# A change to a kernel

A Trainium2 kernel in raw Bass. Each change is traced through the code before it is run; then its result is given, and at the end why.

## The inputs

From the reference program:

~~~python
D_MODEL = 1024
BATCH = 1
SEQ = 256
DEPTH = 1
CHUNK = 64
RWKV_HEAD_DIM = 64
RWKV_WIDTH = D_MODEL
RWKV_HEADS = RWKV_WIDTH // RWKV_HEAD_DIM
CONV_WIDTH = D_MODEL
CONV_KERNEL = 31
DECAY_LORA = D_MODEL // 16
A_LORA = D_MODEL // 16
V_LORA = D_MODEL // 32
G_LORA = D_MODEL // 8
D_FF = -(-8 * D_MODEL // (3 * 256)) * 256
N_IN_COLS = 3 * RWKV_WIDTH + 2 * CONV_WIDTH + 2 * D_MODEL
RMS_EPS = 1e-6
LN_EPS = 1e-5
GN_EPS = 64e-5
DEPTH_2 = 2
N_MIXERS = 2
N_SSD = (DEPTH_2 + 1) // 2
N_FOX = DEPTH_2 // 2
EPS = 1e-6
SSD_EXPAND = 2
SSD_D_INNER = SSD_EXPAND * D_MODEL
SSD_HEAD_DIM = 64
SSD_HEADS = SSD_D_INNER // SSD_HEAD_DIM
SSD_GROUPS = 4
SSD_HPG = SSD_HEADS // SSD_GROUPS
SSD_STATE = 128
SSD_CONV = 4
SSD_CHUNK = 128
SSD_CONV_DIM = SSD_D_INNER + 2 * SSD_GROUPS * SSD_STATE
SSD_IN_DIM = SSD_D_INNER + SSD_CONV_DIM + SSD_HEADS
FOX_HEAD_DIM = 64
FOX_HEADS = D_MODEL // FOX_HEAD_DIM
FOX_D = FOX_HEADS * FOX_HEAD_DIM
FOX_IN_DIM = 4 * FOX_D + FOX_HEADS
def setup_inputs(seed=0):
    out = dict(first_inputs(seed))
    for name, value in second_inputs(seed + 1).items():
        if name != "x":
            out[name + "_2"] = value
    return out
def setup_inputs(seed=0):
    import zlib
    import numpy as np
    out = dict(_drawn_inputs(seed))
    spreads = {}
    factors = {'decay_w1': 4.08,
     'decay_w2': 4.126,
     'k_k': 2.744,
     'gn_b': 8.0,
     'conv_b': 4.208,
     'conv_ln_b': 8.0,
     'mix_norm_g_2': 6.533,
     'ffn_norm_g_2': 8.0,
     'ssd_conv_b_2': 7.052,
     'ssd_d_2': 145.309,
     'ssd_norm_g_2': 8.0,
     'fox_b_f_2': 12.407,
     'fox_q_norm_g_2': 88.845,
     'fox_k_norm_g_2': 34.262,
     'ffn_conv_b_2': 8.0,
     'final_norm_g_2': 22.673}
    for name, (base, spread) in spreads.items():
        noise = np.random.default_rng([zlib.crc32(name.encode()), seed]).standard_normal(out[name].shape)
        drawn = base * np.exp(spread * noise) if base else spread * noise
        out[name] = __import__('jax').numpy.asarray(drawn.astype(out[name].dtype))
    for name, factor in factors.items():
        out[name] = (out[name] * factor).astype(out[name].dtype)
    return out
~~~

## The kernel

This version passes the check below. Parts that the changes do not touch are left out, as marked.

~~~python
import itertools
from contextlib import ExitStack
import concourse.bass as bass
from concourse import mybir
F32 = mybir.dt.float32
F32R = mybir.dt.float32r
ALU = mybir.AluOpType
ACT = mybir.ActivationFunctionType
AX_X = mybir.AxisListType.X
P = 128
T = 256
D = 1024
KC = D // P
# ... lines 14 to 51 left out
def build(nc, a, out):
    ctx = ExitStack()
    with ctx:
# ... lines 55 to 112 left out
        Z_FIRST = list(itertools.accumulate(Z_CHUNK, initial=Z_EARLY))
        DVE_TAPS = (3, 4, 4, 4, 4)
        DVE_EARLY = CONV_TAPS - sum(DVE_TAPS)
        PAIR_BANKS = ((4, 7), (5, 6))
        INV_BANKS = PAIR_BANKS[0]
        LN_SUM, LN_VAR, LN_SCALE = len(DVE_TAPS), len(DVE_TAPS) + 1, len(DVE_TAPS) + 2
        LAB_BLOCK, SUB_BLOCK, SUB_STEPS = 2, 8, (3, 3, 3, 2, 1, 1, 1, 1)
        x_tok = pj[:, 40:48, :].rearrange("p a b -> p (a b)").rearrange("p (c d) -> p c d", c=2)
        par_tok = pj[:, 48:52, :].rearrange("p a b -> p (a b)")[:, 0:par_tiles * P].rearrange("p (t c) -> p t c", c=P)
        tmp2 = sub[:, 0:8, :]
        w2 = pj[:, 8 * V:8 * V + 12, :].rearrange("p a b -> p (a b)")
        LORA = 8
        lora_w, lora_a, lora_g = sub[0:64, LORA, :], sub[64:128, LORA, :], sub[:, LORA + 1, :]
        bk = pj[:, 40:56, :].rearrange("p a b -> p (a b)").rearrange("p (k c j s) -> p k c j s", k=KC, c=NCHUNK, j=2)
        region = pj[:, 72:88, :].rearrange("p a b -> p (a b)")
        side = [slice(64 * q, 64 * q + 64) for q in range(2)]
        quarter = [slice(CHUNK * r, CHUNK * r + CHUNK) for r in range(4)]
        g_buf = [region[side[q], 0:1024].rearrange("p (h n) -> p h n", h=RWKV_HEADS) for q in range(2)]
        uv = [region[side[q], 1024:2048] for q in range(2)]
        inverse = region[:, 2048:3072].rearrange("p (c m h t) -> p c m h t", c=NCHUNK, m=2, h=2)
        keys_scaled = region[:, 3328:3840].rearrange("p (k r) -> p k r", k=KC)
        x_buf = region[:, 3072:3328].rearrange("p (h m v) -> p h m v", h=2, m=2)
        flat_sub = sub[:, :, :].rearrange("p a b -> p (a b)")
        lt = flat_sub[:, 0:1024].rearrange("p (s t) -> p s t", t=CHUNK)
        mt = flat_sub[:, 1024:2048].rearrange("p (s t) -> p s t", t=CHUNK)
        lab_t = flat_sub[:, 2048:2048 + RWKV_HEADS * T // 4]
        BLOCK = CHUNK // 2
        def diagonal(first):
            v = flat_sub[:, first:first + 2 * BLOCK * (CHUNK + 1)].rearrange("p (b x) -> p b x", b=2)
            return v[:, :, 0:BLOCK * CHUNK].rearrange("p b (s t) -> p b s t", t=CHUNK)[:, :, :, 0:BLOCK]
        lt_diag, mt_diag = diagonal(0), diagonal(1024)
        lt_corner, mt_corner = lt[:, 0:BLOCK, BLOCK:CHUNK], mt[:, 0:BLOCK, BLOCK:CHUNK]
        prod_diag = flat_sub[:, 2048:2048 + 2 * BLOCK * BLOCK].rearrange("p (b s t) -> p b s t", b=2, t=BLOCK)
        SLAB = 4
        bk_t = [flat_sub[side[q], 0:1024] for q in range(2)]
        state = flat_sub[:, 2048:2560].rearrange("p (m v) -> p m v", m=KC)
        act_hi = nc.alloc_sbuf_tensor_at("act_hi", [P, FC, T], F32R, offset=arena_base)
        act_lo = nc.alloc_sbuf_tensor_at("act_lo", [P, FC, T], F32R, offset=arena_base + FC * T * 4)
        OUT_FFN = 8
        g_tile = [sub[:, i, :] for i in (0, 1)]
        s_tile = [sub[:, i, :] for i in (2, 3)]
        u_tile = [sub[:, i, :] for i in (4, 5)]
        a_tile = [sub[:, i, :] for i in (6, 7)]
        c_tile = [sub[:, i, :] for i in (8, 9)]
        z_t, xbc, y_ssd = pj[:, 0:16, :], pj[:, 16:40, :], pj[:, 40:56, :]
        x_gain = pj[:, 40:48, :]
        xdt = pj[:, 56:72, :].rearrange("p a b -> p (a b)").rearrange("p (c f) -> p c f", c=2)
        x_hi_plain = nc.alloc_sbuf_tensor_at("x_hi_plain", [P, KC * T], F32, offset=x_hi_base)
        x_lo_plain = nc.alloc_sbuf_tensor_at("x_lo_plain", [P, KC * T], F32, offset=x_hi_base + KC * T * 4)
        xdt_end = x_lo_plain[:, :]
        NATT = 6
        att = [pj[:, t:t + 2, :].rearrange("p a b -> p (a b)").rearrange("p (h l) -> p h l", l=P) for t in (80, 82, 72, 74, 76, 78)]
        cbm = pj[:, 84:88, :].rearrange("p a b -> p (a b)").rearrange("p (c g l) -> p c g l", c=2, g=SSD_GROUPS)
        st_ssd = pj[:, 88:96, :].rearrange("p a b -> p (a b)")
        conv_in = [sub[:, i, :] for i in range(4)]
        dt_z, dt_e, dt, acs = (sub[0:SSD_HEADS, i, :] for i in (8, 9, 10, 11))
        tok_heads = sb("tok_heads", [P, 5, SSD_HEADS])
        da_end = small[:, 0:P]
        eab = y_ssd[:, :, P:T]
        dt_w = pj[:, 90, :].rearrange("p (k n) -> p k n", n=SSD_HEADS)
        acs_exp = small[:, P:T]
        b_tok = x_hi_plain[:, 0:512].rearrange("p (g n) -> p g n", g=SSD_GROUPS)
        skip_diag = [t[:, P * i:P * i + P] for t in (scan_mask, rs) for i in range(2)]
        skip_diag += [x_hi_plain[:, 512 + P * i:512 + P * i + P] for i in range(SSD_Z - 4)]
        yz_hi = nc.alloc_sbuf_tensor_at("yz_hi", [P, SSD_Z, T], F32R, offset=arena_base + 56 * T * 4)
        yz_lo = nc.alloc_sbuf_tensor_at("yz_lo", [P, SSD_Z, T], F32R, offset=arena_base + 16 * T * 4)
        q_t, k_t, v_t, gate_t = (pj[:, 8 * i:8 * i + 8, :] for i in range(4))
        o_fox = v_t
        o_hi, o_lo = act_hi[:, 0:KC, :], act_hi[:, KC:2 * KC, :]
        fox_tmp = pj[:, 32:40, :]
        rstd_tok = sb("rstd_tok", [P, 2])
        o_tok = [pj[:, 32 + 2 * i:34 + 2 * i, :].rearrange("p a b -> p (a b)") for i in range(2)]
        key_bias = [pj[:, 40:48, :].rearrange("p a b -> p (a b)").rearrange("p (h k) -> p h k", k=P),
# ... lines 186 to 191 stand in the diff
        fox_w = pj[:, 73, 0:KC * FOX_HEADS].rearrange("p (k n) -> p k n", n=FOX_HEADS)
        def fox_unit(i):
            q, r = divmod(i, O_GROUP)
            first = 2 * O_GROUP * (q // 2) + 4 * (r // 2) + r % 2
            return q % 2, (first, first + 2), 2 * O_GROUP * q + first % (2 * O_GROUP)
        pj4 = pj[:, :, :].rearrange("p (s k) t -> p s k t", k=KC)
        x_last = pj[:, 48:56, :].rearrange("p a b -> p (a b)").rearrange("p (c d) -> p c d", c=2)
        gain_last = pj[:, 56:60, :].rearrange("p a b -> p (a b)")
        y_tok = pj[:, 60:68, :].rearrange("p a b -> p (a b)").rearrange("p (c d) -> p c d", c=2)
        sq_last = sub[:, 10:12, :].rearrange("p a b -> p (a b)")
        stat_last = pj[:, 68, 0:8].rearrange("p (s c) -> p s c", c=2)
        cum_neg = dt_z
        pb = [ctx.enter_context(nc.psum_tensor(f"pb{i}", [P, 512], F32)) for i in range(8)]
        def u_rows(c, r):
            v = uv[c % 2][CHUNK:2 * CHUNK, :].rearrange("p (m r h v) -> p r m h v", m=2, r=4, h=2)
            return v[:, r].rearrange("p m h v -> p m (h v)")
        def u_out(r):
            return pb[4][quarter[r], 0:T].rearrange("p (m n) -> p m n", m=2)
        acs_dram = nc.dram_tensor("acs_dram", [3, SSD_HEADS, P], F32, kind="Internal").ap()
        sub_in = nc.dram_tensor("sub_in", [P, RWKV_HEADS * T // 4], F32, kind="Internal").ap()
        bonus_dram = nc.dram_tensor("bonus_dram", [RWKV_HEADS, T], F32, kind="Internal").ap()
        cum_dram = nc.dram_tensor("cum_dram", [FOX_HEADS, T], F32, kind="Internal").ap()
        HALF = UNIT_COLS // 2
        halves = (slice(0, HALF), slice(HALF, UNIT_COLS))
        def cols(ap, first):
            v = ap.rearrange("(k p) n -> p k n", p=P)
            return lambda u: [(c, v[:, :, bass.ds(first + UNIT_COLS * u + c.start, HALF)]) for c in halves]
        def gate_up(g, up):
            parts = [w.rearrange("(k p) n -> p k n", p=P) for w in (g, up)]
            return lambda u: [(c, v[:, :, bass.ds(HALF * u, HALF)]) for c, v in zip(halves, parts)]
        def k_split(ap, nkc, parts):
            v = ap.rearrange("(k p) n -> p k n", p=P)
            def source(u):
                k0 = sum(nkc[:u % parts])
                n0 = UNIT_COLS * (u // parts)
                return [(c, v[:, k0:k0 + nkc[u % parts], n0 + c.start:n0 + c.stop]) for c in halves]
            return source
        def k_halves(ap, nkc, parts):
            v = ap.rearrange("(k p) n -> p k n", p=P)
            def source(u):
                k0, nk = sum(nkc[:u % parts]), nkc[u % parts]
                n0 = UNIT_COLS * (u // parts)
                return [(k, v[:, k0 + k.start:k0 + k.stop, n0:n0 + UNIT_COLS]) for k in (slice(0, KC // 2), slice(KC // 2, nk))]
            return source
        w_in = a["w_in"][0]
        down_kc = [8, 7, 7]
        up2, down2 = a["ffn_w_up_2"], a["ffn_w_down_2"]
        L = {}
        order = []
        def layer(name, sources, nkc, **kw):
            L[name] = Layer(name, sources, nkc, **kw)
            order.append(L[name])
        def lora_in(u):
            return [(slice(0, 64), a["decay_w1"][0].rearrange("(k p) n -> p k n", p=P)),
                    (slice(64, 128), a["a_1"][0].rearrange("(k p) n -> p k n", p=P)),
                    (slice(128, 256), a["g_1"][0].rearrange("(k p) n -> p k n", p=P))]
        layer("rk", cols(w_in, 0), [KC] * 4)
        layer("lora_in", lora_in, [KC], dmas=(3, 0))
        layer("v", cols(w_in, 2 * D), [KC] * 2)
        layer("ug", cols(w_in, 3 * D), [KC] * 4)
        layer("z", cols(w_in, 5 * D), [KC] * 4)
        layer("conv_out", cols(a["w_conv_out"][0], 0), [KC] * 2)
        layer("rwkv_out", cols(a["w_rwkv_out"][0], 0), [KC] * 2)
        layer("w_out", cols(a["w_out"][0], 0), [KC] * 2)
        layer("up0", gate_up(a["ffn_w_gate"][0], a["ffn_w_up"][0]), [KC] * 11)
        layer("down0", k_split(a["ffn_w_down"][0], down_kc, 3), down_kc * 2, k_split=3)
        layer("ssd_z", cols(a["ssd_w_in_2"][0], 0), [KC] * 4)
        layer("ssd_xbc", cols(a["ssd_w_in_2"][0], SSD_INNER), [KC] * 6)
        layer("ssd_out", k_split(a["ssd_w_out_2"][0], [8, 8], 2), [8, 8] * 2, k_split=2)
        layer("up1", gate_up(up2[0][:, 0:FF], up2[0][:, FF:2 * FF]), [KC] * 11)
        layer("down1", k_split(down2[0], down_kc, 3), down_kc * 2, k_split=3)
        layer("fox_qk", cols(a["fox_w_in_2"][0], 0), [KC] * 4)
        layer("fox_v", k_halves(a["fox_w_in_2"][0][:, 2 * D:3 * D], [KC], 1), [KC] * 2, by_k=True)
# ... lines 265 to 670 left out
        def _(act):
# ... lines 672 to 1055 left out
            for i in range(16):
# ... lines 1057 to 1066 left out
                if i in STATE_AFTER:
                    state_copy(STATE_AFTER.index(i))
# ... lines 1069 to 1089 left out
                    if ly.k_split == 1 and u + m:
                        norm_tile(n, M_PER_UNIT * u + m - 1)
                    if n > 3 and (u, m) == (len(ly) - 1, 0):
                        log_exp()
                return hook
            act_layer(act, L["ssd_out"], early_tiles(L["ssd_out"], 3), nxt=L["up1"])
            norm_tile(3, KC - 1)
            ffn(1, L["up1"], L["down1"], L["fox_qk"], early_tiles(L["down1"], 4))
            norm_tile(4, KC - 1)
            def head_roots(i, t):
                act.wait_ge(sem("fox_sum"), i + 1)
                if i:
                    act.wait_ge(sem("qk_ready"), i)
                for b in range(4):
                    ins = act.activation(tmp2[:, 2 * b:2 * b + 2, :], pb[4 + b][:, :], ACT.Ln, bias=eps[:, 0:1], scale=1.0 / HEAD)
                    ins.then_inc(sem("fox_root"), 1)
                act.wait_ge(sem("fox_root"), 4 * (i + 1))
                act.activation(tmp2, tmp2, ACT.Exp, scale=-0.5).then_inc(sem("fox_rms"), 1)
            def head_squares(i, t, blocks):
                act.wait_ge(sem("evac_done"), blocks + BANKS)
                if i:
                    act.wait_ge(sem("fox_sum"), i)
                act.activation(fox_tmp, t, ACT.Square).then_inc(sem("fox_sq"), 1)
            def q_norm(u, m):
                if (u, m) == (2, 0):
                    head_squares(0, q_t, L["fox_qk"].evac0 + KC)
                if (u, m) == (2, 1):
                    log_exp()
                    act.wait_ge(sem("abs_ready"), 2)
                    link(act.activation(dt_e[0:FOX_HEADS, :], dt_e[0:FOX_HEADS, :], ACT.Exp, scale=-1.0))
                    act.activation(dt_e[0:FOX_HEADS, :], dt_e[0:FOX_HEADS, :], ACT.Ln, bias=1.0).then_inc(sem("log_ready"), 1)
                if (u, m) == (3, 0):
                    head_roots(0, q_t)
            act_layer(act, L["fox_qk"], q_norm, begin=lambda: norm_root(4), nxt=L["fox_v"])
            def k_norm(u, m):
                if (u, m) == (0, 0):
                    head_squares(1, k_t, L["fox_qk"].evac1)
                if (u, m) == (0, 3):
                    head_roots(1, k_t)
            act_layer(act, L["fox_v"], k_norm, nxt=L["fox_g"])
            def o_head(k):
                act.wait_ge(sem("o_ready"), 2 * (k // O_GROUP + 1))
                act.activation(o_hi[:, k, :], o_fox[:, k, :], ACT.Copy).then_inc(sem("x_hi_ready"), 1)
            def fox_head(j):
                if j < KC:
                    act_head(act, L["fox_g"], j // M_PER_UNIT, j // M_PER_UNIT, j % M_PER_UNIT)
                else:
                    act_head(act, L["fox_out"], 0, 0, j - KC)
            def gate_sigmoid(g):
                act.wait_ge(sem("evac_done"), L["fox_g"].evac0 + BANKS + O_GROUP * (g + 1))
                t = gate_t[:, O_GROUP * g:O_GROUP * (g + 1), :]
                act.activation(t, t, ACT.Sigmoid).then_inc(sem("fox_gate"), 1)
            for i in range(FOX_UNITS + 2):
                if i < FOX_UNITS:
                    (qc, heads, c), s = fox_unit(i), i % NS
                    n = (qc + 1) * P
                    act.wait_ge(sem("max_ready"), i + 1)
                    for h in range(2):
                        x = c + 2 * h
                        ins = act.activation(sc[s][:, h, 0:n], sc[s][:, h, 0:n], ACT.Exp, bias=fox_stat[:, 0, x:x + 1],
                                             accum_out=fox_stat[:, 1, x:x + 1])
                        if h:
                            ins.then_inc(sem("exp_ready"), 1)
                        else:
                            go(ins)
                if i >= 2:
                    j = i - 2
                    n, s = 2 * (j // O_GROUP % 2 + 1) * P, j % NS
                    act.wait_ge(sem("turned"), j + 1)
                    if j >= NS:
                        act.wait_ge(sem("pv_done"), j - NS + 1)
                    act.activation(pt[s][:, 0:n], pb[2 + j % 2][:, 0:n], ACT.Copy).then_inc(sem("pt_ready"), 1)
                if i % 2 == 0 and i // 2 + LOOKAHEAD < KC + LOOKAHEAD:
# ... lines 1163 to 1171 stand in the diff
            ffn(2, L["up2"], L["down2"], down_hook=down2_hook)
            for c in range(2):
                if c:
                    act.wait_ge(sem("sq_ready"), 6 * KC + 3)
                row_squares(1, c)
                act.wait_ge(sem("row_bias"), 1)
                act.wait_ge(sem("sq_ready"), 6 * KC + 3 + c)
                link(act.activation(stat_last[:, 3, c:c + 1], stat_last[:, 1, c:c + 1], ACT.Ln, scale=1.0 / D, bias=stat_last[:, 2, c:c + 1]))
                act.activation(stat_last[:, 3, c:c + 1], stat_last[:, 3, c:c + 1], ACT.Exp, scale=-0.5).then_inc(sem("rstd_ready"), 1)
                act.wait_ge(sem("rstd_ready"), RSTD_NORM[5] + c + 1)
                act.wait_ge(sem("row_gained"), 3 + c)
                y = y_tok[:, c, UNIT_COLS:D]
                act.activation(y, y, ACT.Copy, scale=stat_last[:, 3, c:c + 1]).then_inc(sem("y_tok_ready1"), 1)
        @block.vector
        def _(dve):
            ch = Chain(dve, "dve_chain")
            go, sync, link = ch.go, ch.sync, ch.link
            stt, tt, ts = dve.scalar_tensor_tensor, dve.tensor_tensor, dve.tensor_scalar
            def low(n, k):
                name, o = NORMS[n]
                dve.wait_ge(sem("x_hi_ready"), X_BASE[n] + k + 1)
                stt(x_lo[:, k, :], x_res[:, k, :], par_col(name, o + k), x_hi[:, k, :].bitcast(F32),
                    ALU.mult, ALU.subtract).then_inc(sem("x_lo_ready"), 1)
            def add_square(before, k):
                if k > 1:
                    dve.wait_ge(sem("sq_acc"), before + k - 1)
                tt(sub[:, 0, :], sub[:, 0, :], sub[:, k, :], ALU.add).then_inc(sem("sq_acc"), 1)
            def norm_scale(n):
                dve.wait_ge(sem("rstd_ready"), RSTD_NORM[n])
            def scaled(dst):
                def out_block(u, m):
                    j = M_PER_UNIT * u + m
                    o = dst(j) if isinstance(u, int) else pj[:, bass.ds(j + dst(None), 1), :].rearrange("p a b -> p (a b)")
                    tt(o, pb[m][:, 0:T], rstd[:, :], ALU.mult).then_inc(sem("evac_done"), 1)
                return out_block
            for i in range(BANKS):
                dve.nop().then_inc(sem("evac_done"), 1)
            for k in range(KC):
                dve.wait_ge(sem("x_turned"), k // 2 + 1)
                dve.tensor_copy(x_res[:, k, :], pb[3 + k // 2][:, T * (k % 2):T * (k % 2) + T]).then_inc(sem("x_ready"), 1)
            dve.wait_ge(sem("par_turned"), 1)
            dve.tensor_copy(par[:, 0:P], pb[1][:, 0:P]).then_inc(sem("par_copied"), 1)
            dve.wait_ge(sem("par_copied"), 1)
            dve_rest(dve, L["rk"], 0, 0, 0)
            for k in range(KC):
                low(0, k)
            for m in range(1, LOOKAHEAD):
                dve_rest(dve, L["rk"], 0, 0, m)
            def params_in():
                for b in range(-(-(par_tiles - 1) // 4)):
                    dve.wait_ge(sem("par_turned"), b + 2)
                    c0 = P + 512 * b
                    n = min(n_rows - c0, 512)
                    go(dve.tensor_copy(par[:, c0:c0 + n], pb[4 + b][:, 0:n]))
                sync()
                ts(keep[:, 0:3 * KC], par[:, col["mu_rkv"]:col["mu_rkv"] + 3 * KC], -1.0, 1.0, ALU.mult, ALU.add).then_inc(sem("lora_steps"), 1)
                ts(keep[:, 3 * KC:4 * KC], par[:, col["k_a"]:col["k_a"] + KC], -1.0, 1.0, ALU.mult, ALU.add).then_inc(sem("lora_steps"), 1)
            def mix_shift(i, tiles):
                for k in tiles:
                    dve.wait_ge(sem("mix_kept"), KC * (i if i < 2 else 4) + k + 1)
                    o = slot((R, K, V)[i])[:, k, 1:T]
                    stt(o, unmixed[i][:, k, 0:T - 1], par_col("mu_rkv", KC * i + k), o, ALU.mult, ALU.add).then_inc(sem("mixed"), 1)
            def scale_lora(parts):
                s0 = L["lora_in"].u0 % 2
                dve.wait_ge(sem(f"landed{s0}0"), L["lora_in"].landed[0][0])
                dve.wait_ge(sem(L["lora_in"].free[1][0][0]), L["lora_in"].free[1][0][1])
                for i, (c, n) in parts:
                    mu = par[:, col["mu_wag"] + KC * i:col["mu_wag"] + KC * i + KC].unsqueeze(2).broadcast_to([P, KC, n])
                    tt(raw[s0][:, :, HALF + c:HALF + c + n], raw[s0][:, :, c:c + n], mu, ALU.mult).then_inc(sem("lora_steps"), 1)
            def rk_hook(u, m):
                if (u, m) == (1, 0):
                    params_in()
                if u == 2 and m:
# ... lines 1245 to 1726 left out
                return hook
            dve_layer(dve, L["ssd_out"], residual, early_rests(L["ssd_out"], 3), nxt=L["up1"])
            low(3, KC - 1)
            ffn(1, L["up1"], L["down1"], residual, L["fox_qk"], early_rests(L["down1"], 4))
            low(4, KC - 1)
            nh = FOX_HEADS
            def norm_head(i):
                t, g = ((q_t, fox_g[:, 2:3]), (k_t, fox_g[:, 1:2]))[i]
                dve.wait_ge(sem("fox_rms"), i + 1)
                stt(t, t, g, tmp2, ALU.mult, ALU.mult).then_inc(sem("qk_ready"), 1)
            def qk_hook(u, m):
                if (u, m) == (1, 0):
                    gain_in(4)
                    go(ts(fox_g[:, 2:3], fox_g[:, 0:1], HEAD ** -0.5, None, ALU.mult))
                if (u, m) == (1, 3):
                    dve.wait_ge(sem("narrow_done"), 2)
                    dve.wait_ge(sem("rstd_turned"), 1)
                    for c in range(2):
                        go(dve.tensor_copy(rstd_tok[:, c:c + 1], pb[6][:, P * c:P * c + 1]))
                    link(tt(dt_z[0:nh, :], pb[4][0:nh, 0:T], rstd[0:nh, :], ALU.mult))
                    link(ts(dt_z[0:nh, :], dt_z[0:nh, :], heads_col[0:nh, 2:3], None, ALU.add))
                    stt(dt_e[0:nh, :], dt_z[0:nh, :], -1.0, dt_z[0:nh, :], ALU.mult, ALU.max).then_inc(sem("abs_ready"), 1)
                if (u, m) == (2, 3):
                    dve.wait_ge(sem("log_ready"), 2)
                    link(stt(dt[0:nh, :], dt_z[0:nh, :], 0.0, dt_e[0:nh, :], ALU.min, ALU.subtract))
                    link(dve.tensor_tensor_scan(acs[0:nh, 0:P], ones[0:nh, :], dt[0:nh, 0:P], 0.0, ALU.mult, ALU.add))
                    link(dve.tensor_tensor_scan(acs[0:nh, P:T], ones[0:nh, :], dt[0:nh, P:T], acs[0:nh, P - 1:P], ALU.mult, ALU.add))
                    ts(cum_neg[0:nh, :], acs[0:nh, :], -1.0, None, ALU.mult).then_inc(sem("cum_fox"), 1)
                if (u, m) == (3, 2):
                    sync()
                    norm_head(0)
            dve_layer(dve, L["fox_qk"], scaled(lambda j: tile(0, j)), qk_hook, begin=lambda: norm_scale(4), nxt=L["fox_v"])
            ly = L["fox_v"]
            for u in range(len(ly)):
                for m in range(M_PER_UNIT):
                    split_next(dve_rest, dve, ly, L["fox_g"], u, u % 2, m, u == len(ly) - 1)
                    if (u, m) == (1, 0):
                        norm_head(1)
                dve.wait_ge(sem("block_done"), ly.item0 + M_PER_UNIT * (u + 1) + BANKS)
                for c in range(2):
                    ts(v_tok[:, c, UNIT_COLS * u:UNIT_COLS * u + UNIT_COLS], pb[2 * u + c][:, :], rstd_tok[:, c:c + 1], None,
                       ALU.mult).then_inc(sem("evac_done"), M_PER_UNIT // 2)
            def o_rest(k):
                dve.wait_ge(sem("x_hi_ready"), X_BASE["fox"] + k + 1)
                tt(o_lo[:, k, :], o_fox[:, k, :], o_hi[:, k, :].bitcast(F32), ALU.subtract).then_inc(sem("x_lo_ready"), 1)
            def fox_rest(j):
                if j < KC:
                    dve_rest(dve, L["fox_g"], j // M_PER_UNIT, j // M_PER_UNIT, j % M_PER_UNIT)
                else:
                    dve_rest(dve, L["fox_out"], 0, 0, j - KC)
            def o_scale(q):
                dve.wait_ge(sem("exp_ready"), O_GROUP * (q + 1))
                r = slice(2 * O_GROUP * q, 2 * O_GROUP * (q + 1))
                link(dve.reciprocal(fox_stat[:, 2, r], fox_stat[:, 1, r]))
                dve.wait_ge(sem("pv_done"), O_GROUP * (q + 1))
                if q >= 2:
                    dve.wait_ge(sem("o_turned"), q - 1)
                tt(o_tok[q % 2].rearrange("p (h d) -> p h d", d=HEAD), pb[4 + 3 * (q % 2)][:, :].rearrange("p (h d) -> p h d", d=HEAD),
                   fox_stat[:, 2, r].unsqueeze(2).broadcast_to([P, 2 * O_GROUP, HEAD]), ALU.mult).then_inc(sem("o_scaled"), 1)
            def o_gate(q):
                g, qc = divmod(q, 2)
                dve.wait_ge(sem("o_turned"), q + 1)
                dve.wait_ge(sem("fox_gate"), g + 1)
                t, m = slice(P * qc, P * qc + P), slice(O_GROUP * g, O_GROUP * (g + 1))
                tt(o_fox[:, m, t], pb[6][:, :].rearrange("p (r l) -> p r l", l=P), gate_t[:, m, t], ALU.mult).then_inc(sem("o_ready"), 1)
            for i in range(FOX_UNITS + 6):
                if i < FOX_UNITS:
                    (qc, heads, x), s = fox_unit(i), i % NS
                    n = (qc + 1) * P
                    if i in (0, O_GROUP):
                        dve.wait_ge(sem("key_bias_ready"), qc + 1)
                    dve.wait_ge(sem("score_done"), i + 1)
                    if i >= NS:
# ... lines 1800 to 1807 stand in the diff
                    dve.wait_ge(sem("masked"), i + 1)
                    dve.tensor_reduce(fox_stat[:, 0, x:x + 3:2], sc[s][:, :, 0:n], AX_X, ALU.max, negate=True).then_inc(sem("max_ready"), 1)
                if i % 2 and i < FOX_UNITS:
                    fox_rest(i // 2 + LOOKAHEAD)
                if i >= 7 and (i - 7) % O_GROUP == 0:
                    o_scale((i - 7) // O_GROUP)
                if i >= 9 and (i - 9) % O_GROUP == 0:
                    o_gate((i - 9) // O_GROUP)
                if FOX_UNITS <= i < FOX_UNITS + O_GROUP:
                    o_rest(i - FOX_UNITS)
            for k in range(O_GROUP, KC):
                o_rest(k)
            dve_layer(dve, L["fox_out"], residual, early_rests(L["fox_out"], 5), nxt=L["up2"])
            low(5, KC - 1)
            ffn(2, L["up2"], L["down2"], None)
            def gain_rows(b, c):
                half = slice(UNIT_COLS * b, UNIT_COLS * b + UNIT_COLS)
                dve.wait_ge(sem("x_ready"), 6 * KC + 2 * b + c + 1)
                tt(y_tok[:, c, half], x_last[:, c, half], gain_last[:, half], ALU.mult).then_inc(sem("row_gained"), 1)
            def add_rows(b, c):
                t = x_last[:, c, UNIT_COLS * b:UNIT_COLS * b + UNIT_COLS]
                tt(t, t, pb[4 + 2 * b + c][:, :], ALU.add).then_inc(sem("x_ready"), 1)
            ly = L["down2"]
            n_units = len(ly)
            for u in range(n_units):
                for m in range(M_PER_UNIT):
                    split_next(dve_rest, dve, ly, None, u, u % 2, m, u == n_units - 1)
                    if (u, m) == (ly.k_split - 1, M_PER_UNIT - 1):
                        dve.wait_ge(sem("res_ready"), 4)
                        dve.wait_ge(sem("block_done"), ly.item0 + M_PER_UNIT * ly.k_split + BANKS)
                        for c in range(2):
                            add_rows(0, c)
                    if (u, m) == (ly.k_split, 1):
                        dve.wait_ge(sem("small_loaded"), 16 * 14)
                        for c in range(2):
                            gain_rows(0, c)
                    if (u, m) == (ly.k_split + 1, 1):
                        dve.wait_ge(sem("sq_ready"), 6 * KC + 2)
                        ts(stat_last[:, 2, :], stat_last[:, 0, :], 1.0 / D, RMS_EPS, ALU.mult, ALU.add).then_inc(sem("row_bias"), 1)
            dve.wait_ge(sem("rows_done"), 1)
            add_rows(1, 0)
            gain_rows(1, 0)
            dve.wait_ge(sem("block_done"), ly.item1 + BANKS)
            add_rows(1, 1)
            gain_rows(1, 1)
            for c in range(2):
                dve.wait_ge(sem("rstd_ready"), RSTD_NORM[5] + c + 1)
                dve.wait_ge(sem("row_gained"), 2)
                y = y_tok[:, c, 0:UNIT_COLS]
                ts(y, y, stat_last[:, 3, c:c + 1], None, ALU.mult).then_inc(sem("y_tok_ready0"), 1)
        @block.tensor
        def _(pe):
            mm = pe.matmul
            def tile_sums(tiles):
                for i in tiles:
                    ins = mm(pb[7][:, 0:T], ones[:, :], sub[:, i, :], start=i == tiles[0], stop=i == tiles[-1])
                return ins
            def norm_sums(n):
                pe.wait_ge(sem("sq_acc"), ACC_NORM[n])
                if n > 2:
                    pe.wait_ge(sem("sq_ready"), KC * n + KC)
                tile_sums((0, 1) if n <= 2 else (0, KC - 1)).then_inc(sem("ssq_done"), 1)
            def head_sums(src, bank0=4):
                for k in range(KC):
                    ins = mm(pb[bank0 + k // 2][:, T * (k % 2):T * (k % 2) + T], blk[:, :], src[:, k, :], start=True, stop=True)
                return ins
            def feature_sums(o, src):
                for k in range(KC):
                    ins = mm(o, ones[:, :], src[:, k, :], start=k == 0, stop=k == KC - 1)
                return ins
            def turn(o, i):
                n = i.shape[0]
                return pe.transpose(o, i, ident[0:n, 0:n])
# ... lines 1881 to 2176 left out
                            mm(pb[2 + j % 2][:, P * i2:P * i2 + P], ident[:, :], y_ssd[:, 2 * hq + i2, P:T], start=i2 == 0, stop=False, skip_group_check=True)
                        pe.wait_ge(sem("skip_made"), hq + 1)
                        for i2 in range(2):
                            m = 2 * hq + i2
                            mm(pb[2 + j % 2][:, P * i2:P * i2 + P], skip_diag[m], xbc[:, m, P:T], start=False, stop=False, skip_group_check=True)
                    for r in range(4):
                        h = 4 * hq + r
                        ins = mm(pb[2 + j % 2][64 * (h % 2):64 * (h % 2) + 64, P * (r // 2):P * (r // 2) + P],
                                 xdt[:, c, 64 * h:64 * h + 64], att[j % NATT][:, r, :], start=c == 0, stop=True, skip_group_check=c == 1)
                    ins.then_inc(sem("y_done"), 1)
                if i % 2 == 0 and 2 <= i // 2 + 2 < 8:
                    turn_x(*divmod(i // 2 + 2, 4))
                if i in (1, 3, 5, 7):
                    chunk_state(i // 2)
                if i in (3, 5, 7, 9):
                    state_product(i // 2 - 1)
                if i in (13, 15):
                    group_squares((i - 13) // 2)
            for g in (2, 3):
                group_squares(g)
            pe.wait_ge(sem("y_out_ssd"), 16)
            pe_layer(pe, L["ssd_out"], yz_hi, yz_lo, "yz_lo_ready", 0)
            pe_layer(pe, L["up1"], x_hi, x_lo, "x_lo_ready", X_BASE[3], before_last=lambda: norm_sums(3))
            pe_layer(pe, L["down1"], act_hi, act_lo, "act_lo_ready", FC * 1)
            def q_sums(u, m):
                if (u, m) == (1, 2):
                    pe.wait_ge(sem("small_loaded"), 16 * 13)
                    narrow_product(fox_w, FOX_HEADS, 2)
                    pe.wait_ge(sem("rstd_ready"), RSTD_NORM[4])
                    for c in range(2):
                        ins = turn(pb[6][:, P * c:P * c + P], rstd[:, P * c:P * c + P])
                    ins.then_inc(sem("rstd_turned"), 1)
                if (u, m) == (2, 2):
                    pe.wait_ge(sem("abs_ready"), 2)
                    pe.wait_ge(sem("fox_sq"), 1)
                    head_sums(fox_tmp).then_inc(sem("fox_sum"), 1)
            pe_layer(pe, L["fox_qk"], x_hi, x_lo, "x_lo_ready", X_BASE[4], q_sums, before_last=lambda: norm_sums(4))
            ly = L["fox_v"]
            for u in range(len(ly)):
                pe.wait_ge(sem("evac_done"), ly.evac0 + BANKS - (2 if u == 0 else 0))
                for m in range(M_PER_UNIT):
                    pe.wait_ge(sem("w_lo_ready"), ly.item0 + M_PER_UNIT * u + m + 1)
                    for k in (2 * m, 2 * m + 1):
                        hi, lo = (piece(ly, u, w[m], KC, m)[:, k - 2 * m, :] for w in (w_hi, w_lo))
                        for c in range(2):
                            t, o = slice(P * c, P * c + P), pb[2 * u + c][:, :]
                            mm(o, x_hi[:, k, t], hi, start=k == 0, stop=False)
                            mm(o, x_hi[:, k, t], lo, start=False, stop=False)
                            ins = mm(o, x_lo[:, k, t], hi, start=False, stop=k == KC - 1)
                    ins.then_inc(sem("block_done"), 1)
                    if (u, m) == (0, 1):
                        pe.wait_ge(sem("fox_sq"), 2)
                        pe.wait_ge(sem("fox_root"), 4)
                        head_sums(fox_tmp).then_inc(sem("fox_sum"), 1)
            def o_turns(q):
                pe.wait_ge(sem("o_scaled"), q + 1)
                if q:
                    pe.wait_ge(sem("o_ready"), q)
                for r in range(O_GROUP):
                    ins = turn(pb[6][:, P * r:P * r + P], o_tok[q % 2][:, P * r:P * r + P])
                ins.then_inc(sem("o_turned"), 1)
            pe.wait_ge(sem("evac_done"), L["fox_v"].evac0 + BANKS + M_PER_UNIT)
            pe.wait_ge(sem("qk_ready"), 2)
            gates = L["fox_g"]
            for i in range(FOX_UNITS + 3):
                if i < FOX_UNITS:
                    qc, heads, _ = fox_unit(i)
                    n = (qc + 1) * P
                    if i >= 2:
                        pe.wait_ge(sem("masked"), i - 1)
                    for h in range(2):
                        m, rows = heads[h] // 2, slice(64 * (heads[h] % 2), 64 * (heads[h] % 2) + 64)
                        ins = mm(pb[i % 2][:, n * h:n * h + n], q_t[rows, m, P * qc:P * qc + P], k_t[rows, m, 0:n], start=True, stop=True)
# ... lines 2250 to 2257 stand in the diff
                    for k in range(KC):
                        mm(pb[5][:, 0:T], w_hi[w][:, k, :], x_hi[:, k, :], start=k == 0, stop=False)
                        mm(pb[5][:, 0:T], w_hi[w][:, k, :], x_lo[:, k, :], start=False, stop=False)
                        ins = mm(pb[5][:, 0:T], w_lo[w][:, k, :], x_hi[:, k, :], start=False, stop=k == KC - 1)
                    ins.then_inc(sem("block_done"), 1)
                if 2 <= i < FOX_UNITS + 2:
                    j = i - 2
                    nb, s = j // O_GROUP % 2 + 1, j % NS
                    pe.wait_ge(sem("exp_ready"), j + 1)
                    if j >= 2:
                        pe.wait_ge(sem("pt_ready"), j - 1)
                    for h in range(2):
                        for b in range(nb):
                            ins = turn(pb[2 + j % 2][:, P * (nb * h + b):P * (nb * h + b) + P], sc[s][:, h, P * b:P * b + P])
                    ins.then_inc(sem("turned"), 1)
                if i >= 3:
                    j = i - 3
                    q, r = divmod(j, O_GROUP)
                    (qc, heads, _), s = fox_unit(j), j % NS
                    nb = qc + 1
                    pe.wait_ge(sem("pt_ready"), j + 1)
                    if r == 0 and q >= 2:
                        pe.wait_ge(sem("o_scaled"), q - 1)
                    for h in range(2):
                        f = HEAD * heads[h]
                        o = HEAD * (heads[h] % (2 * O_GROUP))
                        for b in range(nb):
                            ins = mm(pb[4 + 3 * (q % 2)][:, o:o + HEAD],
                                     pt[s][:, P * (nb * h + b):P * (nb * h + b) + P], v_tok[:, b, f:f + HEAD], start=b == 0, stop=b == nb - 1)
                    ins.then_inc(sem("pv_done"), 1)
                if i >= 8 and (i - 8) % O_GROUP == 0:
                    o_turns((i - 8) // O_GROUP)
            pe_layer(pe, L["fox_out"], o_hi, o_lo, "x_lo_ready", X_BASE["fox"], halfway=lambda: o_turns(3))
            def residual_turns(u, m):
                if not (isinstance(u, int) and (u, m) == (8, 0)):
                    return
                pe.wait_ge(sem("rstd_ready"), RSTD_NORM[5])
                for i in range(4):
                    c, b = divmod(i, 2)
                    for r in range(4):
                        ins = turn(pb[4 + i][:, P * r:P * r + P], x_res[:, 4 * b + r, P * c:P * c + P])
                    ins.then_inc(sem("x_turned"), 1)
            pe_layer(pe, L["up2"], x_hi, x_lo, "x_lo_ready", X_BASE[5], residual_turns, before_last=lambda: norm_sums(5))
            ly = L["down2"]
            pe.wait_ge(sem("res_ready"), 4)
            def row_products(u, sides):
                n, part = divmod(u, ly.k_split)
                k0, nk = ly.first_k(u), ly.nkc[u]
                for m in range(M_PER_UNIT):
                    pe.wait_ge(sem("w_lo_ready"), ly.item0 + M_PER_UNIT * u + m + 1)
                    for k in range(2 * m, min(2 * m + 2, nk)):
                        if n == 0:
                            pe.wait_ge(sem("act_lo_ready"), FC * 2 + k0 + k + 1)
                        hi, lo = (piece(ly, u, w[m], nk, m)[:, k - 2 * m, :] for w in (w_hi, w_lo))
                        for c in sides:
                            t, o = slice(P * c, P * c + P), pb[4 + 2 * n + c][:, :]
                            mm(o, act_hi[:, k0 + k, t], hi, start=part == 0 and k == 0, stop=False)
                            mm(o, act_hi[:, k0 + k, t], lo, start=False, stop=False)
                            ins = mm(o, act_lo[:, k0 + k, t], hi, start=False, stop=part == ly.k_split - 1 and k == nk - 1)
                    if 1 in sides:
                        ins.then_inc(sem("block_done"), 1)
                if 1 not in sides:
                    ins.then_inc(sem("rows_done"), 1)
            for u in range(len(ly) - 1):
                row_products(u, (0, 1))
            row_products(len(ly) - 1, (0,))
            row_products(len(ly) - 1, (1,))
def kernel(**inputs):
    import numpy as _np
    import concourse.bacc as _bacc
    from concourse import mybir as _mybir
    from concourse.bass_utils import run_bass_kernel_spmd as _run
    nc = _bacc.Bacc("TRN2", target_bir_lowering=False, num_devices=1)
# ... lines 2331 to 2341 left out
~~~

## The check

Each version is built for the chip and then run in the instruction-level simulator with its race detector on. The run must end, and the outputs must be finite and agree with the reference within bounds. A version can fail by a data race, a semaphore race, a deadlock, NaN or inf, wrong values, a read of memory that it has not written, or a refusal by the build. The simulator fills memory that was never written with NaN and refuses most reads of bytes that still belong to an earlier tile. The race detector takes semaphore waits and drains, with what follows from them, as order. Queue order serves between TensorE's matmuls and transposes, except in the row-tile case below; on another engine it does not order a compute instruction's write after an earlier compute instruction's read, whatever the distance. It also counts as data races, when nothing orders them, two engines on one PSUM bank and 32-partition quadrant, reads included; two matmuls from different row tiles of one tiling mode into one bank and quadrant; and two Pool instructions in which different Q7 cores both read or both write the same 16 partitions, the cores being counted from each operand's start partition. A wait on an engine's compute instruction covers its earlier compute instructions. Most reads of SBUF or PSUM bytes last written under another tensor's name are refused, padding included.

## Change 1, to the kernel above

~~~diff
--- before.py
+++ after.py
@@ -186,6 +186,7 @@
                     pj[:, 80:96, :]]
         v_tok = pj[:, 48:56, :].rearrange("p a b -> p (a b)").rearrange("p (c f) -> p c f", c=2)
         NS, FOX_UNITS, O_GROUP = 4, 16, 4
+        GATE_STEPS = (0, 2, 4, 6, 8, 10, 13, 16)
         sc = [pj[:, 56 + 2 * i:58 + 2 * i, :] for i in range(NS)]
         pt = [pj[:, 64 + 2 * i:66 + 2 * i, :].rearrange("p a b -> p (a b)") for i in range(NS)]
         fox_stat = pj[:, 72, :].rearrange("p (s h) -> p s h", h=2 * FOX_UNITS)
@@ -1163,9 +1164,10 @@
                     fox_head(i // 2 + LOOKAHEAD)
                 if i == 9:
                     gate_sigmoid(0)
-                if i == FOX_UNITS - 1:
-                    gate_sigmoid(1)
-            for k in range(KC):
+            for k in range(O_GROUP):
+                o_head(k)
+            gate_sigmoid(1)
+            for k in range(O_GROUP, KC):
                 o_head(k)
             act_layer(act, L["fox_out"], early_tiles(L["fox_out"], 5), nxt=L["up2"])
             norm_tile(5, KC - 1)
@@ -1800,8 +1802,8 @@
                         dve.wait_ge(sem("turned"), i - NS + 1)
                     tt(sc[s][:, :, 0:n], pb[i % 2][:, 0:2 * n].rearrange("p (h k) -> p h k", k=n),
                        key_bias[qc][:, heads[0]:heads[1] + 1:2, 0:n], ALU.add).then_inc(sem("masked"), 1)
-                if i % 2 and i < FOX_UNITS:
-                    j = i // 2
+                if i - 1 in GATE_STEPS:
+                    j = GATE_STEPS.index(i - 1)
                     dve.wait_ge(sem("block_done"), L["fox_g"].item0 + j + 1 + BANKS)
                     tt(gate_t[:, j, :], pb[5][:, 0:T], rstd[:, :], ALU.mult).then_inc(sem("evac_done"), 1)
                 if i < FOX_UNITS:
@@ -2250,8 +2252,8 @@
                     ins.then_inc(sem("score_done"), 1)
                 if i == 0:
                     pe.wait_ge(sem("evac_done"), L["fox_v"].evac1 + BANKS)
-                if i % 2 == 0 and i < FOX_UNITS:
-                    j = i // 2
+                if i in GATE_STEPS:
+                    j = GATE_STEPS.index(i)
                     pe.wait_ge(sem("w_lo_ready"), gates.item0 + j + 1)
                     pe.wait_ge(sem("evac_done"), gates.evac0 + BANKS + j)
                     w = j % M_PER_UNIT
~~~

### Trace

1. Hunks in order.
   - Setup: adds `GATE_STEPS = (0, 2, 4, 6, 8, 10, 13, 16)`, eight Python integers.
   - ACT: `gate_sigmoid(1)` moves from i = 15 to after `o_head(0..3)`. It touches `gate_t` tiles 4..7, `evac_done`, `fox_gate`, `x_hi_ready`.
   - DVE: gate evacuations (pb[5] into `gate_t[:, j, :]`) move to i = 1, 3, 5, 7, 9, 11, 14, 17.
   - PE: gate products into pb[5] move to i = 0, 2, 4, 6, 8, 10, 13, 16.

2. Are all eight gates still produced and evacuated? The PE loop is `range(FOX_UNITS + 3)`, i to 18, so 16 is reached. The DVE loop is `range(FOX_UNITS + 6)`, i to 21, so 17 is reached. At DVE i = 0, -1 is not in the tuple. Both sides get j = 0..7 in order. The count is 8 on each side, so `evac_done` and `block_done` end at their old totals.

3. pb[5] reuse. PE, before gate j, does `pe.wait_ge(sem("evac_done"), gates.evac0 + BANKS + j)`. Gate 0 is preceded by the fox_v evacuations. Gate 6 at PE 13 needs the evacuation of gate 5, from DVE 11. Gate 7 at PE 16 needs that of gate 6, from DVE 14. DVE waits `L["fox_g"].item0 + j + 1 + BANKS` on `block_done` before each read. Output products use pb[4] and pb[7], turns use pb[6], scores pb[0..1], probability turns pb[2..3]. None of these is bank 5, so no two engines meet in it unordered.

4. Can PE 13 and DVE 14 block each other? PE 13 wants `masked` 12 (DVE 11), then gate 5 evacuated (DVE 11), then `exp_ready` 12 (ACT 11), `pt_ready` 10, and for pv j = 10 `pt_ready` 11 (ACT 12). DVE 14 wants `score_done` 15 from PE 14 and `turned` 11 from PE 12, then block 6 from PE 13. PE 14 wants `masked` 13, from DVE 13. No arrow points forward.

5. Tail, run by hand.
   - DVE 15: `score_done` 16 (PE 15), masks, reduces, then `fox_rest`, then `o_scale(2)` needing `pv_done` 12, set at PE 14.
   - DVE 16: only `o_rest(0)`, waiting for `x_hi_ready` from ACT `o_head(0)`.
   - ACT reaches `o_head(0)` after i = 17, which needs `turned` 16 from PE 17.
   - PE 16: gate 7 needs gate 6 evacuated (DVE 14); the turn for j = 14 needs `exp_ready` 15; `o_turns(2)` needs `o_scaled` 3 (DVE 15) and `o_ready` 2 (DVE 13).
   - PE 17: `exp_ready` 16 (ACT 15) and `pt_ready` 14, both available without DVE 16.

   So ACT leaves its loop, and `o_head(0..3)` wait for `o_ready` 2, already given by `o_gate(0)` and `o_gate(1)` at DVE 9 and 13.

6. Does the moved sigmoid close a cycle with `o_gate(2)`? DVE 17 first evacuates gate 7 (the `i - 1 in GATE_STEPS` block stands before `o_gate`), then waits `o_turned` 3 (PE 16) and `fox_gate` 2. ACT gives `fox_gate` 2 after `evac_done` reaches `evac0 + BANKS + 8`, which that evacuation supplies. ACT's earlier instructions, `o_head(0..3)`, do not depend on DVE 17. Had the order inside DVE 17 been reversed, this would hang; it is not.

7. Remaining tail. DVE 18 and 19 run `o_rest(2)` and `o_rest(3)`; `o_scale(3)` at 19 needs `pv_done` 16 (PE 18) and `o_turned` 2. PE enters `fox_out`, whose `halfway` calls `o_turns(3)`: `o_scaled` 4 from DVE 19 and `o_ready` 3 from DVE 17. DVE 21 then waits `o_turned` 4; `fox_gate` 2 already stands. ACT `o_head(4..7)` wait for `o_ready` 4, given there. The interior of `pe_layer` is left out, but its early tiles were satisfied by o_rest(0..3), and that dependency keeps its shape.

8. Weight slots: `w = j % M_PER_UNIT`, and ACT and DVE prepare tile i // 2 + LOOKAHEAD on the old schedule. LOOKAHEAD and the waits of `act_head` are left out. With LOOKAHEAD 3, ACT 14 writes slot 2 (tile 10), last read by gate 6 at PE 13. ACT 14 has waited `max_ready` 15, which DVE 14 gives after evacuating gate 6, so the printed waits alone order it. ACT 12 writes slot 1, read by gate 5 at PE 10, evacuated at DVE 11. `fox_rest` at DVE 15 follows DVE 14's wait for block 6. Slot 3, read by gate 7, would be refilled after the loops: ACT has by then waited for evacuation 8, and DVE for block 8.

9. With LOOKAHEAD 4, ACT 14 and DVE 15 would want gate 7's block from PE 16. PE 16 needs `pt_ready` 13 through PE 15 (ACT 14, before its `fox_head`), `masked` 14, and the gate-6 evacuation (DVE 14). The gate product stands before PE 16's turns and `o_turns(2)`, so a wait there would still resolve; whether one is written cannot be read from the printed lines.

10. Memory aliases. `o_hi` is `act_hi[:, 0:KC, :]`, at the arena base, and may lie over `q_t`; `o_lo` likewise over `k_t`. Neither reaches `gate_t` (pj tiles 24..31), so `o_head(0..3)` before the sigmoid does not touch tiles 28..31. The last reads of q_t and k_t are PE 15, and ACT's `turned` 16 covers them. `o_rest` follows ACT.

11. x_hi, x_lo and rstd are now read later, at PE 16 and DVE 17. Their next writers belong to norm 5, whose ACT work is queued after `gate_sigmoid(1)`, hence after gate 7's product and evacuation. DVE's `low(5, ...)` comes later in its own queue, after DVE 17's wait for block 8 on `x_lo`.

12. Sigmoid in place: tiles 4..7 are all written before the count of 8, and `o_gate(2)` and `o_gate(3)` read only after `fox_gate` 2. `gate_sigmoid(0)` at ACT 9 needs four evacuations, DVE 1, 3, 5 and 7, unchanged. Values are identical. All operands keep their engine, dtype and shape.

13. Weighing: the riskiest new access is the late gate 7, evacuated at DVE 17 and consumed by the moved sigmoid. It is closed by ACT's `evac_done` wait and by the evacuation standing ahead of `o_gate(2)`. The residual doubt is the unseen slot waits. The forecast is a pass.

Verdict before the run: it passes the check (chance of passing: 90 in 100).

### Result

The version passed the check. It also gave the right result on a Trainium2 chip.

## Why change 1 passed

A near version deadlocked:

~~~text
DeadlockException: Deadlock detected!
simulate(): machine quiescent with 18 timeline(s) still parked — deadlock:
  core 0 I-16465: parked on SemWait { wait: SyncWait { sync_type: semaphore, id: 220, ant_name: Some("x_lo_ready"), wait_mode: sem_ge_imm, wait_value: Some(65), wait_reg: None }, receive_overhead_ns: 12 }
  core 0 I-17836: parked on SemWait { wait: SyncWait { sync_type: semaphore, id: 107, ant_name: Some("w_lo_ready"), wait_mode: sem_ge_reg, wait_value: None, wait_reg: Some("SP_tmp_505") }, receive_overhead_ns: 0 }
[cut]
~~~

From that version to this one:

~~~diff
--- before.py
+++ after.py
@@ -1165,7 +1165,8 @@
                 if i == 9:
                     gate_sigmoid(0)
-                if i == FOX_UNITS + 1:
-                    gate_sigmoid(1)
-            for k in range(KC):
+            for k in range(O_GROUP):
+                o_head(k)
+            gate_sigmoid(1)
+            for k in range(O_GROUP, KC):
                 o_head(k)
             act_layer(act, L["fox_out"], early_tiles(L["fox_out"], 5), nxt=L["up2"])
~~~

The change could most easily have broken at the tail, between ACT and DVE. With `GATE_STEPS` ending in 16, gate 7 is evacuated at DVE trip 17. Trip 16 holds `o_rest(0)`, which waits on `x_hi_ready` from `o_head(0)`. `gate_sigmoid(1)` waits for `evac0 + BANKS + 8`, which only trip 17 completes.

Here `for k in range(O_GROUP): o_head(k)` stands before `gate_sigmoid(1)`. Those heads need only `o_ready` 2, given by `o_gate` at DVE trips 9 and 13. DVE passes trip 16, evacuates gate 7 ahead of `o_gate(2)`, and ACT then gives `fox_gate` 2. The later heads need `o_ready` 4, which follows.

The near version ran the sigmoid at ACT trip 17, before every `o_head`. ACT waited for DVE 17, while DVE 16 waited for `o_head(0)`: a cycle. The visible message names `x_lo_ready` 65, the semaphore that `o_rest(0)` never raised. That is likely PE's `fox_out` wait. The `w_lo_ready` wait is likely downstream. The cycle's own two waits are not in the visible part. The rule, that each engine runs its queue in order so a wait blocks everything behind it, is supported by the code and the skill pages on engine queues.

The trace in hindsight. Step 5 decided it, with step 6: DVE 16 waits for `o_head(0)`, which needs only `o_ready` 2, and gate 7's evacuation precedes `o_gate(2)`. Step 13 names that second order but leaves out the heads standing before the sigmoid, the placement by which the near version differs.

Step 4 is false in "`masked` 13, from DVE 13". DVE trip i raises `masked` to i + 1, so 13 comes from DVE 12; the conclusion stands.

Steps 8 and 9 rested on the left-out LOOKAHEAD and `act_head` waits. Step 10 guessed that `o_hi` may overlie `q_t`, and step 7 assumed the interior of `pe_layer`. The pass, on the simulator and on the chip, shows no fault from these, without showing which LOOKAHEAD or layout holds.

To carry over. When a producer is moved to a later loop trip, list every wait its engine meets in the trips before it, and check that the engine serving those waits does not first wait for the moved producer.
